# A change to a kernel

A Trainium2 kernel in Tile. Each change is traced through the code before it is run; then its result is given, and at the end why.

## The inputs

From the reference program:

~~~python
D_MODEL = 1024
BATCH = 1
SEQ = 1024
DEPTH = 1
CHUNK = 64
HEAD_DIM = 64
MIX_WIDTH = D_MODEL
A_HEADS = (MIX_WIDTH // 2) // HEAD_DIM
A_KV_HEADS = 2
A_GROUP = A_HEADS // A_KV_HEADS
A_WINDOW = 128
A_BAND_CHUNKS = -(-A_WINDOW // CHUNK) + 1
B_HEADS = (MIX_WIDTH - A_HEADS * HEAD_DIM) // HEAD_DIM
B_LEFT_CHUNKS = 8
B_BAND_CHUNKS = B_LEFT_CHUNKS + 1
B_MAX_REL = 128
D_FF = 4 * D_MODEL
EPS = 1e-6
NEG_INF = -1e30
QA_W = A_HEADS * HEAD_DIM
KA_W = A_KV_HEADS * HEAD_DIM
QB_W = B_HEADS * HEAD_DIM
PROJ_W = QA_W + 2 * KA_W + 3 * QB_W
kernel_name = "hybrid_swa_sink_chunk_relpos_block"
_drawn_inputs = setup_inputs
def setup_inputs(seed: int = 0) -> dict:
    key = jax.random.key(seed)
    ks = jax.random.split(key, 13)
    f32 = jnp.float32
    def nrm(k, shape, scale):
        return jax.random.normal(k, shape, f32) * scale
    return {
        "x": nrm(ks[0], (BATCH, SEQ, D_MODEL), 1.0),
        "norm1_g": 1.0 + nrm(ks[1], (DEPTH, D_MODEL), 0.02),
        "w_in": nrm(ks[2], (DEPTH, D_MODEL, PROJ_W), D_MODEL ** -0.5),
        "sinks_a": nrm(ks[3], (DEPTH, A_HEADS), 0.5),
        "rel_bias_b": nrm(ks[4], (DEPTH, B_HEADS, 2 * B_MAX_REL + 1), 0.1),
        "out_norm_a_g": 1.0 + nrm(ks[5], (DEPTH, QA_W), 0.02),
        "out_norm_b_g": 1.0 + nrm(ks[6], (DEPTH, QB_W), 0.02),
        "w_out": nrm(ks[7], (DEPTH, MIX_WIDTH, D_MODEL), MIX_WIDTH ** -0.5),
        "norm2_g": 1.0 + nrm(ks[8], (DEPTH, D_MODEL), 0.02),
        "w_ff1": nrm(ks[9], (DEPTH, D_MODEL, D_FF), D_MODEL ** -0.5),
        "w_ff2": nrm(ks[10], (DEPTH, D_FF, D_MODEL), D_FF ** -0.5),
        "final_norm_g": 1.0 + nrm(ks[11], (D_MODEL,), 0.02),
    }
def setup_inputs(seed=0):
    import zlib
    import numpy as np
    out = dict(_drawn_inputs(seed))
    spreads = {}
    factors = {'out_norm_a_g': 5.267, 'out_norm_b_g': 5.081, 'norm2_g': 3.961, 'final_norm_g': 2.823}
    for name, (base, spread) in spreads.items():
        noise = np.random.default_rng([zlib.crc32(name.encode()), seed]).standard_normal(out[name].shape)
        drawn = base * np.exp(spread * noise) if base else spread * noise
        out[name] = __import__('jax').numpy.asarray(drawn.astype(out[name].dtype))
    for name, factor in factors.items():
        out[name] = (out[name] * factor).astype(out[name].dtype)
    return out
~~~

## The kernel

This version passes the check below. Parts that the changes do not touch are left out, as marked.

~~~python
from contextlib import ExitStack
import concourse.bass as bass
import concourse.tile as tile
from concourse import mybir
from concourse._compat import with_exitstack
from concourse.masks import make_identity
F32 = mybir.dt.float32
F32R = mybir.dt.float32r
AF = mybir.ActivationFunctionType
ALU = mybir.AluOpType
PSUM = bass.MemoryType.PSUM
DRAM = bass.MemoryType.DRAM
P = 128
SEQ = 1024
D = 1024
NK = D // P
TB = SEQ // P
HALF = 512
DFF = 4096
NF = DFF // P
HD = 64
EPS = 1e-6
NEG = -1e30
BIG = 3e38
QA0, KA0, VA0, QB0, KB0, VB0 = 0, 512, 640, 768, 1280, 1792
NPAGES = 35
# ... lines 27 to 34 stand in the diff
    ctx: ExitStack,
    tc: tile.TileContext,
    x: bass.AP,
    xT: bass.AP,
    norm1_g: bass.AP,
    w_in: bass.AP,
    sinks: bass.AP,
    relb: bass.AP,
    dist: bass.AP,
# ... lines 44 to 50 left out
):
    nc = tc.nc
    cp = ctx.enter_context(tc.tile_pool(name="cp", bufs=1))
    main = ctx.enter_context(tc.tile_pool(name="main", bufs=1))
    small = ctx.enter_context(tc.tile_pool(name="small", bufs=4))
    dp = ctx.enter_context(tc.tile_pool(name="dp", bufs=1, space=DRAM))
    def f(ap):
        return ap.bitcast(F32)
    def page(shape, name, dt=F32R):
        return main.tile(shape, dt, tag="pg", bufs=NPAGES, name=name)
    def stage(shape, name):
        return main.tile(shape, F32, tag="ws", bufs=3, name=name)
    ident = cp.tile([P, P], F32, name="ident")
    make_identity(nc, ident)
    ones = cp.tile([P, 1], F32, name="ones")
    nc.vector.memset(ones, 1.0)
    eps4 = cp.tile([P, 1], F32, name="eps4")
    nc.vector.memset(eps4, EPS / 4)
    nsink = cp.tile([P, 8], F32, name="nsink")
    psink = cp.tile([P, 8], F32, name="psink")
    ogc = cp.tile([P, 8], F32, name="ogc")
    g1c = cp.tile([P, 8], F32, name="g1c")
# ... lines 73 to 78 stand in the diff
            if pe_order["last"] is not None:
                dep = mybir.DependencyInfo(mybir.DependencyClass.NoSync, mybir.DependencyReason.DATA)
                tc.add_manual_dep(ins.ins, pe_order["last"], dep, reason="program order")
            pe_order["last"] = ins.ins.name
    def matmul(*args, **kw):
        pe(nc.tensor.matmul(*args, **kw))
    def transpose(*args):
        pe(nc.tensor.transpose(*args))
    def split_l(engine, lo, full, hi):
        engine.tensor_tensor(lo, full, f(hi), ALU.subtract)
    def rstd(ss, n, width, name, r=None):
        if r is None:
            r = small.tile([P, width], F32, tag=f"rs{width}", name=f"r_{name}")
        u = small.tile([P, width], F32, tag=f"ru{width}", name=f"u_{name}")
        w = small.tile([P, width], F32, tag=f"rw{width}", name=f"w_{name}")
        q = small.tile([P, width], F32, tag=f"rq{width}", name=f"q_{name}")
        nc.scalar.activation(u, ss, AF.Sqrt, bias=eps4, scale=1.0 / (4 * n))
        nc.vector.tensor_scalar(w, ss, 1.0 / (4 * n), EPS / 4, ALU.mult, ALU.add)
        nc.vector.reciprocal(q, u)
        nc.vector.tensor_tensor(w, w, q, ALU.mult)
        nc.vector.tensor_tensor(w, w, u, ALU.add)
        nc.vector.reciprocal(r, w)
        return r
    def mm3(ps, a, b, start, stop):
# ... lines 103 to 119 stand in the diff
    sp_ = ExitStack()
    sp = sp_.enter_context(tc.tile_pool(name="sp", bufs=1))
    sps = sp_.enter_context(tc.tile_pool(name="sps", bufs=1, space=PSUM))
    r1 = cp.tile([P, TB], F32, name="r1")
# ... lines 124 to 147 stand in the diff
        nc.scalar.activation(R1[:, t * HALF : (t + 1) * HALF], tp, AF.Copy)
    def project(acc, w, t, ks=range(NK)):
# ... lines 150 to 161 stand in the diff
            nc.vector.tensor_tensor(f(st[:, 1]), acc, R1[:, c], ALU.mult)
        nc.scalar.activation(st[:, 0], f(st[:, 1]), AF.Copy)
        if kind[0] == "q":
            split_l(low_engine, st[:, 1], f(st[:, 1]), st[:, 0])
            for s in range(2):
                flip = s if kind == "q" else int(kind[1])
                for hl in range(2):
                    half = hl ^ flip
                    nc.sync.dma_start(f(dst[s][half * HD : (half + 1) * HD, c]), f(st[s * HD : (s + 1) * HD, hl]))
        else:
            split_l(low_engine, dst[2][:, c], f(st[:, 1]), st[:, 0])
            for s in range(2):
                for rep in range(2):
                    nc.sync.dma_start(f(dst[s][rep * HD : (rep + 1) * HD, c]), f(st[s * HD : (s + 1) * HD, 0]))
    def turn_v(st, name, dst, t, psum, tag, bufs):
        tp = psum.tile([P, 4, 2, HD], F32, tag=tag, bufs=bufs, name=f"vt_{name}_{t}")
        for b in range(4):
            transpose(tp[:, b].rearrange("p a c -> p (a c)"), f(st[:, 0, b * P : (b + 1) * P]), ident)
# ... lines 180 to 210 stand in the diff
    dbase = at.tile([P, 2 * P], F32, name="dbase")
    padF = [at.tile([P, 2, 2 * P], F32R, name=f"padF{i}") for i in range(1)]
    padL = [at.tile([P, 2, 2 * P], F32R, name=f"padL{i}") for i in range(2)]
    for T in padF:
        nc.gpsimd.memset(f(T[:, :, P:]), 0.0)
# ... lines 216 to 238 stand in the diff
    def scores(kind, i, Q, K, flip, S):
        k0, n = window(kind, i)
        if n > 512:
            parts = [(S[:, 0, :320], 0, 320), (S[:, 1, :320], 320, 320)]
        else:
            w = max(n, 2 * P)
            parts = [(S[:, 0, :w], 0, w)]
        low = slice(flip * HD, (flip + 1) * HD)
        for hl in range(2):
# ... lines 248 to 264 left out
    def stats(name):
        return [small.tile([P, 4], F32, tag=t, name=f"{t}_{name}") for t in ("nm", "sm", "rc")]
# ... lines 267 to 270 left out
    class Pair:
        def __init__(self, kind, j, Q, K, V, y=None):
            self.kind, self.j, self.Q, self.K, self.V, self.y = kind, j, Q, K, V, y
            self.m = j if kind == "A" else 4 + j
            self.bias, self.out = [], {}
        def biases(self):
            if self.bias:
                return self.bias
            for s in range(2):
                h = 2 * self.j + s
                b = at.tile([P, 5 * P], F32, tag="bias", bufs=2, name=f"b_{self.kind}{h}")
                if self.kind == "A":
                    nc.gpsimd.tensor_scalar(b[:, : 2 * P], dbase, 2.0 ** -(h + 1), None, ALU.mult)
                else:
                    nc.sync.dma_start(b, relb[h])
                    nc.gpsimd.memset(b[:HD, 5 * P - HD :], NEG)
                    nc.gpsimd.memset(b[HD:, :HD], NEG)
                self.bias.append(b)
            return self.bias
        def rows(self, t):
            if t not in self.out:
                self.out[t] = (
                    at.tile([P, HALF], F32, tag="Y", bufs=2, name=f"Y{self.m}_{t}"),
                    at.tile([P, HALF], F32, tag="yc", bufs=1, name=f"yc{self.m}_{t}"),
                )
            return self.out[t]
        def finish(self, t):
            Y, yc = self.out[t]
            c = slice(t * HALF, (t + 1) * HALF)
            if self.j == 0 and t == 0:
                sq[self.kind] = page([P, SEQ], f"sq{self.kind}", F32)
# ... lines 302 to 307 stand in the diff
            if self.y is None:
                nc.sync.dma_start(yd[self.m, :, c], Y)
            else:
                split_y(self.y, c, Y, self.m)
    class UnitA:
        def __init__(self, pair, i0):
            self.pair, self.i0, self.name = pair, i0, f"A{pair.j}_{i0}"
            self.first = [lambda s=s: self.score(s) for s in range(2)]
            self.second = [lambda: self.turn(0), lambda: self.turn(1), lambda: self.apply(0), lambda: self.apply(1)]
            self.P = {}
            self.T = {}
            self.banks = [[x for x in ((i0 - 1, (0,)), (i0 + 1, (1,))) if x[0] >= 0], [(i0, (0, 1))]]
        def score(self, s):
            p, j = self.pair, self.pair.j
# ... lines 322 to 328 stand in the diff
            for b in range(2):
                c = slice(2 * s + b, 2 * s + b + 1)
                self.P[b, s] = exponentials(
                    "A", self.i0 + b, p.biases()[s], nsink[:, h : h + 1],
                    self.S[:, s, b : b + 1], pt[:, b * 2 * P : (b + 1) * 2 * P], self.nm[:, c], self.sm[:, c],
                )
            if s == 0:
                return
            es = small.tile([P, 2, 2], F32, tag="es", name=f"es_{self.name}")
            sink = psink[:, 2 * j : 2 * j + 2].unsqueeze(2).to_broadcast([P, 2, 2])
            nc.vector.tensor_tensor(es, self.nm.rearrange("p (a b) -> p a b", a=2), sink, ALU.add)
            nc.scalar.activation(es, es, AF.Exp)
            nc.vector.tensor_tensor(self.sm, self.sm, es.rearrange("p a b -> p (a b)"), ALU.add)
            nc.vector.reciprocal(self.rc, self.sm)
            for (b, s), (k0, n, q) in self.P.items():
                engine = nc.gpsimd if (b, s) in POOL_NORM else nc.vector
                engine.tensor_scalar(q[:, :n], q[:, :n], self.rc[:, 2 * s + b : 2 * s + b + 1], None, ALU.mult)
        def turn(self, u):
            tp = aps.tile([P, HALF], F32, tag="w", bufs=3, name=f"pt_{self.name}_{u}")
            T = self.T[u] = at.tile([P, 2, HALF], F32R, tag="PT", bufs=2, name=f"T_{self.name}_{u}")
            col = 0
            for kb, qs in self.banks[u]:
                for b in qs:
                    for s in range(2):
                        k0, _, q = self.P[b, s]
                        transpose(tp[:, col : col + P], q[:, (kb - k0) * P : (kb - k0 + 1) * P], ident)
                        col += P
            split_transposed(tp[:, :col], T, 0, col)
        def apply(self, u):
            p = self.pair
            if u == 0:
                self.av = aps.tile([P, 2, 2, P], F32, tag="av", bufs=1, name=f"av_{self.name}")
            av = self.av.rearrange("p a b c -> p (a b c)")
            col = 0
            for n, (kb, qs) in enumerate(self.banks[u]):
                w = 2 * P * len(qs)
                for hl in range(2):
                    matmul(
                        av[:, qs[0] * 2 * P : qs[0] * 2 * P + w], p.V[kb // 4][:, kb % 4, p.j // 2],
                        self.T[u][:, hl, col : col + w],
                        start=u == 0 and n == 0 and hl == 0, stop=u == 1 and hl == 1, skip_group_check=True,
                    )
                col += w
            if u == 0:
                return
            ym, yc = p.rows(self.i0 // 4)
            c = slice(self.i0 % 4 * P, (self.i0 % 4 + 2) * P)
            v = lambda a: a.rearrange("p (a b) -> p a b", a=2)
            for s in range(2):
                row = slice(s * HD, (s + 1) * HD)
                nc.scalar.activation(v(yc[row, c]), self.av[HD:, :, s, :], AF.Copy)
                nc.vector.tensor_tensor(v(ym[row, c]), self.av[:HD, :, s, :], v(yc[row, c]), ALU.add)
            if self.i0 % 4 == 2:
                p.finish(self.i0 // 4)
    class UnitB:
        def __init__(self, pair, s, t):
            self.pair, self.s, self.t, self.h = pair, s, t, 2 * pair.j + s
            self.i0, self.name = 4 * t, f"B{self.h}_{t}"
            self.kbs = list(range(max(0, self.i0 - 4), self.i0 + 4))
            self.first = [lambda b=b: self.score(b) for b in range(4)]
            self.second = [lambda n=n: self.step(n) for n in range(len(self.kbs) + 1)]
            self.P = {}
            self.T = {}
        def score(self, b):
            p, h = self.pair, self.h
            if b == 0:
# ... lines 395 to 401 stand in the diff
            )
            nc.vector.reciprocal(self.rc[:, c], self.sm[:, c])
            nc.vector.tensor_scalar(q[:, :n], q[:, :n], self.rc[:, c], None, ALU.mult)
        def step(self, n):
            if n < len(self.kbs):
                self.turn(self.kbs[n])
            if n > 0:
                self.apply(self.kbs[n - 1])
        def span(self, kb):
            return range(max(kb, self.i0), min(kb + 4, self.i0 + 3) + 1)
        def turn(self, kb):
            qs = self.span(kb)
            w = len(qs) * P
            tp = aps.tile([P, HALF], F32, tag="w", bufs=3, name=f"pt_{self.name}_{kb}")
            for n, i in enumerate(qs):
                k0, _, q = self.P[i]
                transpose(tp[:, n * P : (n + 1) * P], q[:, (kb - k0) * P : (kb - k0 + 1) * P], ident)
            c0 = (qs[0] - self.i0) * P
            if w == P:
                front = c0 == 0
                pads = padF if front else padL
                T = pads[pad_count[front] % len(pads)]
                pad_count[front] += 1
                lo = 0 if front else P
                c0 -= lo
                split_transposed(tp[:, :w], T, lo, lo + P)
                w = 2 * P
            else:
                T = at.tile([P, 2, HALF], F32R, tag="PT", bufs=2, name=f"T_{self.name}_{kb}")
                split_transposed(tp[:, :w], T, 0, w)
            self.T[kb] = (T, c0, w)
        def apply(self, kb):
            p = self.pair
            first, last = kb == self.kbs[0], kb == self.kbs[-1]
            if first:
                self.av = aps.tile([P, HALF], F32, tag="av", bufs=1, name=f"av_{self.name}")
            T, c0, w = self.T[kb]
            for hl in range(2):
                matmul(
                    self.av[:, c0 : c0 + w], p.V[kb // 4][:, kb % 4, self.s], T[:, hl, :w],
                    start=first and hl == 0, stop=last and hl == 1, skip_group_check=True,
                )
            if not last:
                return
            ym, yc = p.rows(self.t)
            row = slice(self.s * HD, (self.s + 1) * HD)
# ... lines 448 to 454 stand in the diff
        nc.scalar.activation(y[0][:, c], src, AF.Copy, scale=gain)
        nc.vector.scalar_tensor_tensor(y[1][:, c], src, gain, f(y[0][:, c]), ALU.mult, ALU.subtract)
    def group_rstd(kind, psum, tag, bufs, r):
        ps = psum.tile([P, TB], F32, tag=tag, bufs=bufs, name=f"ss_{kind}")
        for tb in range(TB):
            matmul(ps[:, tb : tb + 1], sq[kind][:, tb * P : (tb + 1) * P], ones, start=True, stop=True)
        return rstd(ps, HALF, TB, f"g{kind}", r)
    nc.scalar.dma_start(dbase, dist)
    nc.scalar.dma_start(ogc, og)
    nc.scalar.dma_start(psink, sinks.partition_broadcast(P))
    nc.vector.tensor_scalar(nsink, psink, -1.0, None, ALU.mult)
    def load_y(m):
        st = stage([P, SEQ], f"sty{m}")
        nc.sync.dma_start(st, yd[m])
        y = [page([P, SEQ], f"y{hl}_{m}") for hl in range(2)]
        split_y(y, slice(0, SEQ), st, m)
        return y
    def out_weight(m):
        return load_weight(w_out[m * P : (m + 1) * P, :], [P, D], f"o{m}", pool)
    hres = []
    def out_proj(ys, ws, rr, tb, dh, psum, tag, bufs, name):
        c = slice(dh * HALF, (dh + 1) * HALF)
        h = hres[tb][:, c]
        ps = psum.tile([P, HALF], F32, tag=tag, bufs=bufs, name=f"op_{name}_{tb}_{dh}")
        for q, (y, w) in enumerate(zip(ys, ws)):
            mm3(
                ps, [v[:, tb * P : (tb + 1) * P] for v in y], [v[:, c] for v in w],
                q == 0, q == 3,
            )
            if q == 3:
                nc.vector.scalar_tensor_tensor(h, ps, rr[:, tb : tb + 1], h, ALU.mult, ALU.add)
            yield
    class Filler:
# ... lines 488 to 495 stand in the diff
                    next(item[1])
                    item[2] = True
        def step(self):
            while self.queue:
                self.ready(2)
                try:
                    next(self.queue[0][1])
                    return
                except StopIteration:
                    self.queue.pop(0)
        def steps(self, n):
            self.due += n
            while self.due >= 1:
                self.due -= 1
                self.step()
# ... lines 511 to 516 left out
        for r, work in enumerate(unit.second):
# ... lines 518 to 522 left out
    def out_proj_a():
        ys, ws = [], []
        for m in range(4):
            ys.append(load_y(m))
            ws.append(out_weight(m))
        yield
        for tb in range(TB):
            hres.append(page([P, D], f"h{tb}", F32))
            nc.sync.dma_start(hres[tb], x[tb * P : (tb + 1) * P, :])
            for dh in range(2):
# ... lines 533 to 552 stand in the diff
        while len(ahead) < n and todo:
            unit, name, _ = todo.pop(0)
# ... lines 555 to 565 stand in the diff
        ahead.remove(unit)
        interleave(unit, list(look_ahead(LOOK_AHEAD if unit.name[0] == "A" else 1)), n_fill)
    fill.finish("out")
    rB = small.tile([P, TB], F32, tag="rB", bufs=1, name="rB")
    ap_.close()
    mp = ctx.enter_context(tc.tile_pool(name="mp", bufs=1, reuse_waits="tile"))
    mps = ctx.enter_context(tc.tile_pool(name="mps", bufs=1, space=PSUM, reuse_waits="tile"))
    def page2(shape, name):
        return mp.tile(shape, F32R, tag="pg2", bufs=8, name=name)
    g2b = mp.tile([P, D], F32, tag="gb", name="g2b")
    nc.sync.dma_start(g2b, norm2_g.partition_broadcast(P))
    r2 = cp.tile([P, TB], F32, name="r2")
    n2T = []
    def norm2(tb):
        h = hres[tb]
        tmp = main.tile([P, D], F32, tag="tst", bufs=2, name=f"n2_{tb}")
        nc.vector.tensor_tensor(tmp, h, g2b, ALU.mult)
        t, c = tb // 4, slice((tb % 4) * P, (tb % 4 + 1) * P)
        if tb % 4 == 0:
            new = page if t == 0 else page2
            n2T.append([[new([P, 2, HALF], f"n2T{t}{hl}{g}") for g in range(4)] for hl in range(2)])
        for g in range(2):
            tp = mps.tile([P, 4, P], F32, tag="f2", bufs=2, name=f"tp_{tb}_{g}")
            for k in range(4):
                transpose(tp[:, k, :], tmp[:, (4 * g + k) * P : (4 * g + k + 1) * P], ident)
            for q in range(2):
                hi, lo = (n2T[t][hl][2 * g + q][:, :, c] for hl in range(2))
                nc.scalar.activation(hi, tp[:, 2 * q : 2 * q + 2], AF.Copy)
                split_l(nc.vector, lo, tp[:, 2 * q : 2 * q + 2], hi)
        ss = small.tile([P, 1], F32, tag="ss", name=f"ss2_{tb}")
        junk = main.tile([P, D], F32, tag="tst", bufs=2, name=f"jk_{tb}")
        nc.scalar.activation(junk, h, AF.Square, accum_out=ss)
        nc.vector.tensor_scalar(ss, ss, 1.0 / D, EPS, ALU.mult, ALU.add)
        nc.vector.reciprocal(r2[:, tb : tb + 1], ss)
    ys, ws = [], []
    for m in range(4, 8):
        ys.append(load_y(m) if m < 7 else y7)
        ws.append(out_weight(m))
    def out_proj_b(tb):
        return [out_proj(ys, ws, rB, tb, dh, mps, "mm", 4, "B") for dh in range(2)]
    def run(steps, n=4):
        for _ in range(n):
            next(steps)
    head = out_proj_b(0) + out_proj_b(1)[:1]
# ... lines 610 to 618 stand in the diff
        for steps in out_proj_b(tb):
            run(steps)
# ... lines 621 to 627 stand in the diff
        ps = mps.tile([P, HALF], F32, tag="mm", bufs=4, name=f"f1_{fi}_{t}")
        for k in range(NK):
            n = [n2T[t][hl][k // 2][:, k % 2, :] for hl in range(2)]
            mm3(ps, (w[0][:, k], w[1][:, k]), n, k == 0, k == NK - 1)
        c = slice(t * HALF, (t + 1) * HALF)
        rl = mp.tile([P, HALF], F32, tag="rl", bufs=3, name=f"rl_{fi}_{t}")
        nc.scalar.activation(rl, ps, AF.Relu)
        nc.vector.scalar_tensor_tensor(rl, ps, 0.0, rl, ALU.max, ALU.mult)
        nc.scalar.activation(u[0][:, c], rl, AF.Copy)
        split_l(nc.vector, u[1][:, c], rl, u[0][:, c])
# ... lines 638 to 671 stand in the diff
    for g in groups:
        if pending is None:
            w1s = [w1(fi) for fi in g]
            us = [hidden(fi) for fi in g]
            for t in range(2):
                for n, fi in enumerate(g):
                    ff1(fi, t, w1s[n], us[n])
                    if (t, n) == (0, 0):
                        norm2(TB - 1)
        else:
            us = []
            for fi in g:
                w, u = w1(fi), hidden(fi)
                for t in range(2):
                    ff1(fi, t, w, u)
# ... lines 687 to 698 stand in the diff
def _lay_out(inputs):
    import numpy as np
    a = {n: np.ascontiguousarray(v) for n, v in inputs.items()}
    rel = a["rel_bias_b"][0]
    far = np.repeat(rel[:, 256:], 512, axis=1)
    ext = np.concatenate([far, rel[:, 255:0:-1]], axis=1)
    band = np.stack([ext[:, 127 - p : 127 - p + 640] for p in range(128)], axis=1)
    d = -np.abs(128 + np.arange(128)[:, None] - np.arange(256)[None, :]).astype(np.float32)
# ... lines 707 to 715 left out
def build(arrays):
    import concourse.bacc as _bacc
    nc = _bacc.Bacc("TRN2", target_bir_lowering=False, num_devices=1)
    args = [nc.dram_tensor(f"in_{n}_dram", arrays[n].shape, F32, kind="ExternalInput").ap() for n in _INS]
    args.append(nc.dram_tensor("out_0_dram", (SEQ, D), F32, kind="ExternalOutput").ap())
# ... lines 721 to 729 left out
~~~

## The check

Each version is built for the chip and then run in the instruction-level simulator with its race detector on. The run must end, and the outputs must be finite and agree with the reference within bounds. A version can fail by a data race, a semaphore race, a deadlock, NaN or inf, wrong values, a read of memory that it has not written, or a refusal by the build. The simulator fills memory that was never written with NaN and refuses most reads of bytes that still belong to an earlier tile. Tile gives a tile its slot at its first write; tiles of one tag take their slots in the order in which the code first writes them, while other ready work may be reordered; a deadlock over slots is found when the kernel is built. The race detector takes semaphore waits and drains, with what follows from them, as order. Queue order serves between TensorE's matmuls and transposes, except in the row-tile case below; on another engine it does not order a compute instruction's write after an earlier compute instruction's read, whatever the distance. It also counts as data races, when nothing orders them, two engines on one PSUM bank and 32-partition quadrant, reads included; two matmuls from different row tiles of one tiling mode into one bank and quadrant; and two Pool instructions in which different Q7 cores both read or both write the same 16 partitions, the cores being counted from each operand's start partition. A wait on an engine's compute instruction covers its earlier compute instructions. Most reads of SBUF or PSUM bytes last written under another tensor's name are refused, padding included.

## Change 1, to the kernel above

~~~diff
--- before.py
+++ after.py
@@ -27,8 +27,9 @@
 FG = 2
 LOOK_AHEAD = 2
 START_FILL = 3
-A_FILL = 6
-B_FILL = (8, 16)
+A_FILL = 7
+B_FILL = (10, 15)
+LAST_FILL = ((9, 9), (13, 12))
 POOL_NORM = ((1, 0), (1, 1))
 @with_exitstack
 def kernel_body(
@@ -73,6 +74,14 @@
     nc.scalar.dma_start(g1c, norm1_g)
     warm = cp.tile([P, 1], F32, name="warm")
     nc.scalar.activation(warm, eps4, AF.Sqrt)
+    last_load = [None]
+    def load(dst, src, mark=False):
+        ins = nc.sync.dma_start(dst, src)
+        if last_load[0] is not None:
+            dep = mybir.DependencyInfo(mybir.DependencyClass.NoSync, mybir.DependencyReason.DATA)
+            tc.add_manual_dep(ins.ins, last_load[0], dep, reason="program order")
+        if mark:
+            last_load[0] = ins.ins.name
     pe_order = {"on": False, "last": None}
     def pe(ins):
         if pe_order["on"]:
@@ -103,17 +112,22 @@
         matmul(ps, a[0], b[0], start=start, stop=False)
         matmul(ps, a[0], b[1], start=False, stop=False)
         matmul(ps, a[1], b[0], start=False, stop=stop)
-    def load_weight(src, shape, name, low_engine, parts=1, between=()):
+    def load_weight(src, shape, name, low_engine, cuts=1, pieces=1):
         st = stage(shape, f"st_{name}")
         w = [page(shape, f"w{hl}_{name}") for hl in range(2)]
-        n = shape[1] // parts
-        for i in range(parts):
-            c = slice(i * n, (i + 1) * n)
-            nc.sync.dma_start(st[:, c], src[:, c])
-            nc.scalar.activation(w[0][:, c], st[:, c], AF.Copy)
-            split_l(low_engine, w[1][:, c], st[:, c], w[0][:, c])
-            if i < len(between):
-                between[i]()
+        def steps():
+            n = shape[1] // cuts
+            for i in range(0, shape[1], n):
+                load(st[:, i : i + n], src[:, i : i + n])
+                for j in range(i, i + n, n // pieces):
+                    c = slice(j, j + n // pieces)
+                    nc.scalar.activation(w[0][:, c], st[:, c], AF.Copy)
+                    split_l(low_engine, w[1][:, c], st[:, c], w[0][:, c])
+                yield
+        if cuts > 1:
+            return w, steps()
+        for _ in steps():
+            pass
         return w
     yd = dp.tile([8, P, SEQ], F32, name="yd")
     ap_ = ExitStack()
@@ -124,24 +138,25 @@
     R1 = page([P, SEQ], "R1", F32)
     xT_src = xT.rearrange("(k p) s -> p k s", p=P)
     nT = [[[page([P, 2, HALF], f"nT{t}{hl}{g}") for g in range(4)] for hl in range(2)] for t in range(2)]
-    def load_xT(t, g):
-        xs = sp.tile([P, 2, HALF], F32, tag="xs", bufs=6, name=f"xs{t}{g}")
-        for k in range(2):
-            nc.sync.dma_start(xs[:, k], xT_src[:, 2 * g + k, t * HALF : (t + 1) * HALF])
-        for k in range(2):
-            gain = g1c[:, 2 * g + k : 2 * g + k + 1]
-            hi = nT[t][0][g][:, k]
-            nc.scalar.activation(hi, xs[:, k], AF.Copy, scale=gain)
-            nc.vector.scalar_tensor_tensor(nT[t][1][g][:, k], xs[:, k], gain, f(hi), ALU.mult, ALU.subtract)
+    xs = {}
+    def load_xT(t, k):
+        if k % 2 == 0:
+            xs[t] = sp.tile([P, 2, HALF], F32, tag="xs", bufs=6, name=f"xs{t}{k // 2}")
+        src = xs[t][:, k % 2]
+        nc.sync.dma_start(src, xT_src[:, k, t * HALF : (t + 1) * HALF])
+        gain = g1c[:, k : k + 1]
+        hi, lo = (nT[t][hl][k // 2][:, k % 2] for hl in range(2))
+        nc.scalar.activation(hi, src, AF.Copy, scale=gain)
+        nc.vector.scalar_tensor_tensor(lo, src, gain, f(hi), ALU.mult, ALU.subtract)
     def token_scales(t):
         ss = small.tile([P, 4], F32, tag="ss4", name=f"ss1_{t}")
         for b in range(4):
             tb = 4 * t + b
-            xs = sp.tile([P, D], F32, tag="xr", bufs=4, name=f"xr{tb}")
-            nc.sync.dma_start(xs, x[tb * P : (tb + 1) * P, :])
-            nc.scalar.activation(xs, xs, AF.Square, accum_out=ss[:, b : b + 1])
-        c = slice(4 * t, 4 * t + 4)
-        rstd(ss, D, 4, f"n1_{t}", r1[:, c])
+            xr = sp.tile([P, D], F32, tag="xr", bufs=4, name=f"xr{tb}")
+            load(xr, x[tb * P : (tb + 1) * P, :], True)
+            nc.scalar.activation(xr, xr, AF.Square, accum_out=ss[:, b : b + 1])
+        rstd(ss, D, 4, f"n1_{t}", r1[:, 4 * t : 4 * t + 4])
+    def scales_along(t):
         tp = sps.tile([P, HALF], F32, tag="r", bufs=2, name=f"r1_{t}")
         for b in range(4):
             transpose(tp[:, b * P : (b + 1) * P], r1[:, 4 * t + b : 4 * t + b + 1].to_broadcast([P, P]), ident)
@@ -150,12 +165,15 @@
         for k in ks:
             n = [nT[t][hl][k // 2][:, k % 2, :] for hl in range(2)]
             mm3(acc, (w[0][:, k], w[1][:, k]), n, k == 0, k == NK - 1)
-    def place(acc, kind, name, dst, t, psum, tag, bufs, low_engine):
-        st = main.tile([P, 2, HALF], F32R, tag="tst", bufs=2, name=f"ts_{name}_{t}")
+    def place(acc, kind, name, dst, t, low_engine):
+        if name == "vA":
+            st = page([P, 2, HALF], f"ts_{name}_{t}")
+        else:
+            st = main.tile([P, 2, HALF], F32R, tag="tst", bufs=2, name=f"ts_{name}_{t}")
         c = slice(t * HALF, (t + 1) * HALF)
         if kind == "v":
             nc.vector.tensor_tensor(f(st[:, 0]), acc, R1[:, c], ALU.mult)
-            return lambda: turn_v(st, name, dst, t, psum, tag, bufs)
+            return lambda *where: turn_v(st, name, dst, t, *where)
         if kind[0] == "q":
             nc.vector.scalar_tensor_tensor(f(st[:, 1]), acc, HD**-0.5, R1[:, c], ALU.mult, ALU.mult)
         else:
@@ -180,31 +198,75 @@
         hi = dst[t][:, :, :, :HD]
         nc.scalar.activation(hi, tp, AF.Copy)
         split_l(nc.vector, dst[t][:, :, :, HD:], tp, hi)
-    def proj_weight(c0, name, low_engine, *parts):
-        return load_weight(w_in[:, c0 : c0 + P].rearrange("(k p) c -> p k c", p=P), [P, NK, P], name, low_engine, *parts)
+    def proj_weight(c0, name, low_engine, *cuts):
+        return load_weight(w_in[:, c0 : c0 + P].rearrange("(k p) c -> p k c", p=P), [P, NK, P], name, low_engine, *cuts)
     def new_q(name):
         return [page([P, SEQ], f"Q{name}{s}") for s in range(2)]
     def new_k(name):
         return [page([P, SEQ], f"K{name}{s}") for s in range(3)]
     def new_v(name):
         return [page([P, 4, 2, 2 * HD], f"V{name}{t}") for t in range(2)]
+    def in_proj(c0, kind, name, dst, new):
+        w = proj_weight(c0, name, nc.gpsimd)
+        yield
+        later = None
+        for t in range(2):
+            acc = aps.tile([P, HALF], F32, tag="w", bufs=3, name=f"ip_{name}_{t}")
+            for k in range(NK):
+                project(acc, w, t, (k,))
+                if k == 2 and later:
+                    later(aps, "w", 3)
+                if k == NK - 1:
+                    if t == 0:
+                        dst.extend(new(name))
+                    later = place(acc, kind, name, dst, t, nc.gpsimd)
+                yield
+        if later:
+            yield
+            yield
+            later(aps, "w", 3)
     dve, pool = nc.vector, nc.gpsimd
     KA, VA, Q = new_k("A"), new_v("A"), new_q("A0")
     first = [("k", KA0, "kA", KA), ("q0", QA0, "qA0", Q), ("v", VA0, "vA", VA)]
-    wts = [proj_weight(KA0, "kA", dve, 2, (lambda: load_xT(0, 0), lambda: load_xT(0, 1)))]
-    wts.append(proj_weight(QA0, "qA0", pool, 2, (lambda: load_xT(0, 2), lambda: load_xT(0, 3))))
-    wts.append(proj_weight(VA0, "vA", pool))
-    for g in range(4):
-        load_xT(1, g)
+    def load_steps(plan):
+        for work in plan:
+            if isinstance(work, int):
+                load_xT(0, work)
+            else:
+                next(work)
+    pe_order["on"] = True
+    wk, k_steps = proj_weight(KA0, "kA", dve, 4)
+    wq, q_steps = proj_weight(QA0, "qA0", pool, 2)
+    load_steps([0, k_steps, 1, k_steps, 2, 3, k_steps, q_steps, 4, 5, k_steps, 6, q_steps, 7])
+    wts = [wk, wq, proj_weight(VA0, "vA", pool)]
     token_scales(0)
+    for k in range(NK):
+        load_xT(1, k)
     token_scales(1)
-    for t in range(2):
-        for (kind, c0, name, dst), w in zip(first, wts):
-            acc = sps.tile([P, HALF], F32, tag="ip", bufs=6, name=f"ip_{name}_{t}")
-            project(acc, w, t)
-            later = place(acc, kind, name, dst, t, sps, "r", 2, nc.vector)
-            if later:
-                later()
+    def first_acc(n, t):
+        return sps.tile([P, HALF], F32, tag="ip", bufs=6, name=f"ip_{first[n][2]}_{t}")
+    def first_place(n, t, acc):
+        kind, _, name, dst = first[n]
+        return place(acc, kind, name, dst, t, nc.vector)
+    accs = [first_acc(n, 0) for n in range(3)]
+    for n, ks in ((0, range(6)), (1, range(4)), (0, (6, 7)), (1, range(4, 8)), (2, range(8))):
+        project(accs[n], wts[n], 0, ks)
+    scales_along(0)
+    turns = [first_place(n, 0, accs[n]) for n in range(3)]
+    accs = [first_acc(n, 1) for n in range(3)]
+    project(accs[0], wts[0], 1)
+    project(accs[1], wts[1], 1)
+    Qs = [Q, [], [], []]
+    ahead_A1 = in_proj(QA0 + P, "q0", "qA1", Qs[1], new_q)
+    next(ahead_A1)
+    project(accs[2], wts[2], 1, (0, 1))
+    turns[2](sps, "r", 2)
+    project(accs[2], wts[2], 1, (2, 3))
+    scales_along(1)
+    first_place(0, 1, accs[0])
+    first_place(1, 1, accs[1])
+    project(accs[2], wts[2], 1, range(4, NK))
+    turn_last = first_place(2, 1, accs[2])
     sp_.close()
     aps = ap_.enter_context(tc.tile_pool(name="aps", bufs=1, space=PSUM, reuse_waits="tile"))
     at = ap_.enter_context(tc.tile_pool(name="at", bufs=1, reuse_waits="tile"))
@@ -216,23 +278,6 @@
     for T in padL:
         nc.gpsimd.memset(f(T[:, :, :P]), 0.0)
     pad_count = [0, 0]
-    def in_proj(c0, kind, name, dst):
-        w = proj_weight(c0, name, nc.gpsimd)
-        yield
-        later = None
-        for t in range(2):
-            acc = aps.tile([P, HALF], F32, tag="w", bufs=3, name=f"ip_{name}_{t}")
-            for k in range(NK):
-                project(acc, w, t, (k,))
-                if k == 2 and later:
-                    later()
-                if k == NK - 1:
-                    later = place(acc, kind, name, dst, t, aps, "w", 3, nc.gpsimd)
-                yield
-        if later:
-            yield
-            yield
-            later()
     def window(kind, i):
         nb = min(i, 1 if kind == "A" else 4) + 1
         return i - nb + 1, nb * P
@@ -302,6 +347,9 @@
             acc = sq[self.kind][:, c]
             if self.j == 0:
                 nc.gpsimd.tensor_tensor(acc, Y, Y, ALU.mult)
+            elif self.m == 7 and t == 1:
+                nc.scalar.activation(yc, Y, AF.Square)
+                nc.vector.tensor_tensor(acc, acc, yc, ALU.add)
             else:
                 nc.gpsimd.tensor_tensor(yc, Y, Y, ALU.mult)
                 nc.gpsimd.tensor_tensor(acc, acc, yc, ALU.add)
@@ -322,7 +370,7 @@
             if s == 0:
                 self.nm, self.sm, self.rc = stats(self.name)
                 self.S = aps.tile([P, 2, 2, 2 * P], F32, tag="S", bufs=2, name=f"S_{self.name}")
-            pt = at.tile([P, 5 * P], F32, tag="P", bufs=7, name=f"P_{self.name}_{s}")
+            pt = at.tile([P, 5 * P], F32, tag="P", bufs=5, name=f"P_{self.name}_{s}")
             h = 2 * j + s
             for b in range(2):
                 scores("A", self.i0 + b, p.Q[s], (p.K[j // 2], p.K[2]), j // 2, self.S[:, s, b : b + 1])
@@ -395,7 +443,7 @@
                 self.nm, self.sm, self.rc = stats(self.name)
             c = slice(b, b + 1)
             S = aps.tile([P, 2, 512], F32, tag="S", bufs=2, name=f"S_{self.name}_{b}")
-            pt = at.tile([P, 5 * P], F32, tag="P", bufs=7, name=f"P_{self.name}_{b}")
+            pt = at.tile([P, 5 * P], F32, tag="P", bufs=5, name=f"P_{self.name}_{b}")
             scores("B", self.i0 + b, p.Q[self.s], (p.K[self.s], p.K[2]), self.s, S)
             k0, n, q = self.P[self.i0 + b] = exponentials(
                 "B", self.i0 + b, p.biases()[self.s], BIG, S, pt, self.nm[:, c], self.sm[:, c],
@@ -448,7 +496,8 @@
             nc.scalar.activation(ym[row], self.av[:HD], AF.Copy)
             nc.scalar.activation(yc[row], self.av[HD:], AF.Copy)
             if self.s:
-                nc.gpsimd.tensor_tensor(ym, ym, yc, ALU.add)
+                engine = nc.vector if p.m == 7 and self.t == 1 else nc.gpsimd
+                engine.tensor_tensor(ym, ym, yc, ALU.add)
                 p.finish(self.t)
     def split_y(y, c, src, m):
         gain = ogc[:, m : m + 1]
@@ -488,8 +537,8 @@
         def __init__(self):
             self.queue = []
             self.due = 0.0
-        def add(self, name, work):
-            self.queue.append([name, work, False])
+        def add(self, name, work, started=False):
+            self.queue.append([name, work, started])
         def ready(self, n):
             for item in self.queue[:n]:
                 if not item[2]:
@@ -533,20 +582,20 @@
                 yield from out_proj(ys, ws, rA, tb, dh, aps, "w", 3, "A")
     fill = Filler()
     units = []
-    Qs = [Q] + [new_q(f"A{j}") for j in range(1, 4)]
+    fill.add("A1", ahead_A1, True)
     for j in range(4):
-        if j:
-            fill.add(f"A{j}", in_proj(QA0 + j * P, f"q{j // 2}", f"qA{j}", Qs[j]))
+        if j > 1:
+            fill.add(f"A{j}", in_proj(QA0 + j * P, f"q{j // 2}", f"qA{j}", Qs[j], new_q))
         pair = Pair("A", j, Qs[j], KA, VA)
         units += [(UnitA(pair, i0), f"A{j}", A_FILL) for i0 in range(0, TB, 2)]
     y7 = [page([P, SEQ], f"y{hl}_7") for hl in range(2)]
     for j in range(4):
-        Q, K, V = new_q(f"B{j}"), new_k(f"B{j}"), new_v(f"B{j}")
-        fill.add(f"B{j}", in_proj(KB0 + j * P, "k", f"kB{j}", K))
-        fill.add(f"B{j}", in_proj(QB0 + j * P, "q", f"qB{j}", Q))
-        fill.add(f"B{j}", in_proj(VB0 + j * P, "v", f"vB{j}", V))
+        Q, K, V = [], [], []
+        fill.add(f"B{j}", in_proj(KB0 + j * P, "k", f"kB{j}", K, new_k))
+        fill.add(f"B{j}", in_proj(QB0 + j * P, "q", f"qB{j}", Q, new_q))
+        fill.add(f"B{j}", in_proj(VB0 + j * P, "v", f"vB{j}", V, new_v))
         pair = Pair("B", j, Q, K, V, y7 if j == 3 else None)
-        units += [(UnitB(pair, s, t), f"B{j}", B_FILL[t]) for t in range(2) for s in range(2)]
+        units += [(UnitB(pair, s, t), f"B{j}", B_FILL[t] if j < 3 else LAST_FILL[t][s]) for t in range(2) for s in range(2)]
     fill.add("out", out_proj_a())
     ahead = []
     def look_ahead(n):
@@ -555,11 +604,12 @@
             fill.finish(name)
             ahead.append(unit)
             yield from unit.first
-    pe_order["on"] = True
     todo = list(units)
-    for piece in look_ahead(LOOK_AHEAD):
+    for n, piece in enumerate(look_ahead(LOOK_AHEAD)):
         piece()
         fill.steps(START_FILL)
+        if n == 1:
+            turn_last(aps, "w", 3)
     for unit, name, n_fill in units:
         if unit.name == "B2_0":
             rA = group_rstd("A", aps, "w", 3, None)
@@ -610,9 +660,8 @@
     for steps in head:
         run(steps, 3)
     group_rstd("B", mps, "f2", 2, rB)
-    for steps in head[:2]:
+    for steps in head:
         run(steps, 1)
-    run(head[2], 1)
     run(out_proj_b(1)[1])
     norm2(0)
     for tb in range(2, TB):
@@ -621,7 +670,7 @@
         norm2(tb - 1)
     def w1(fi):
         src = w_ff1[:, fi * P : (fi + 1) * P].rearrange("(k p) c -> p k c", p=P)
-        return load_weight(src, [P, NK, P], f"f1_{fi}", pool)
+        return load_weight(src, [P, NK, P], f"f1_{fi}", pool, 1, 2)
     def hidden(fi):
         return [page([P, SEQ], f"u{hl}_{fi}") for hl in range(2)]
     def ff1(fi, t, w, u):
@@ -638,34 +687,51 @@
     def w2(fi):
         return load_weight(w_ff2[fi * P : (fi + 1) * P, :], [P, D], f"f2_{fi}", pool)
     gfb = []
-    def ff2(us, ws, last):
-        n = len(us)
+    def ff2(us, ws):
+        for tb in range(TB):
+            ps = mps.tile([P, 2, HALF], F32, tag="f2", bufs=2, name=f"f2_{tb}")
+            for dh in range(2):
+                ff2_block(ps[:, dh], us, ws, tb, slice(dh * HALF, (dh + 1) * HALF))
+            h = hres[tb]
+            nc.vector.scalar_tensor_tensor(
+                h, ps.rearrange("p a b -> p (a b)"), r2[:, tb : tb + 1], h, ALU.mult, ALU.add
+            )
+    def ff2_block(ps, us, ws, tb, c):
+        for q, (u, w) in enumerate(zip(us, ws)):
+            mm3(
+                ps, [v[:, tb * P : (tb + 1) * P] for v in u], [v[:, c] for v in w],
+                q == 0, q == len(us) - 1,
+            )
+    def ff2_final(us, ws):
         for tb in range(TB):
             h = hres[tb]
-            r = r2[:, tb : tb + 1]
-            name = f"{tb}_{last}"
-            ps = mps.tile([P, 2, HALF], F32, tag="f2", bufs=2, name=f"f2_{name}")
+            tmp = main.tile([P, D], F32, tag="tst", bufs=2, name=f"fo_{tb}")
+            base = eps4
+            cuts = [0, 512, 1024] if tb < TB - 1 else [0, 512, 768, 1024]
+            for n, (lo, hi) in enumerate(zip(cuts, cuts[1:])):
+                c = slice(lo, hi)
+                ps = mps.tile([P, hi - lo], F32, tag="mm", bufs=4, name=f"fl_{tb}_{n}")
+                ff2_block(ps, us, ws, tb, c)
+                nc.vector.scalar_tensor_tensor(h[:, c], ps, r2[:, tb : tb + 1], h[:, c], ALU.mult, ALU.add)
+                ss = small.tile([P, 1], F32, tag="ssf", bufs=6, name=f"ssf_{tb}_{n}")
+                nc.scalar.activation(tmp[:, c], h[:, c], AF.Square, accum_out=ss)
+                nc.vector.tensor_tensor(h[:, c], h[:, c], gfb[0][:, c], ALU.mult)
+                if hi < D:
+                    part = small.tile([P, 1], F32, tag="bsf", bufs=4, name=f"bsf_{tb}_{n}")
+                    nc.vector.tensor_scalar(part, ss, 1.0 / (4 * D), base, ALU.mult, ALU.add)
+                    base = part
+            u, w, q, r = (small.tile([P, 1], F32, tag=f"{t}f", name=f"{t}f_{tb}") for t in "uwqr")
+            nc.scalar.activation(u, ss, AF.Sqrt, bias=base, scale=1.0 / (4 * D))
+            nc.vector.tensor_scalar(w, ss, 1.0 / (4 * D), base, ALU.mult, ALU.add)
+            nc.vector.reciprocal(q, u)
+            nc.vector.scalar_tensor_tensor(w, w, q, u, ALU.mult, ALU.add)
+            nc.vector.reciprocal(r, w)
             for dh in range(2):
                 c = slice(dh * HALF, (dh + 1) * HALF)
-                for q, (u, w) in enumerate(zip(us, ws)):
-                    mm3(
-                        ps[:, dh], [v[:, tb * P : (tb + 1) * P] for v in u], [v[:, c] for v in w],
-                        q == 0, q == n - 1,
-                    )
-            if not last:
-                nc.vector.scalar_tensor_tensor(h, ps.rearrange("p a b -> p (a b)"), r, h, ALU.mult, ALU.add)
-                continue
-            ss = small.tile([P, 2], F32, tag="ssf", name=f"ssf_{tb}")
-            tmp = main.tile([P, D], F32, tag="tst", bufs=2, name=f"fo_{tb}")
-            for dh in range(2):
-                c = slice(dh * HALF, (dh + 1) * HALF)
-                nc.vector.scalar_tensor_tensor(h[:, c], ps[:, dh], r, h[:, c], ALU.mult, ALU.add)
-                nc.scalar.activation(tmp[:, c], h[:, c], AF.Square, accum_out=ss[:, dh : dh + 1])
-            nc.vector.tensor_tensor(ss[:, :1], ss[:, :1], ss[:, 1:], ALU.add)
-            rf = rstd(ss[:, :1], D, 1, f"nf_{tb}")
-            for dh in range(2):
-                c = slice(dh * HALF, (dh + 1) * HALF)
-                nc.vector.scalar_tensor_tensor(tmp[:, c], h[:, c], rf, gfb[0][:, c], ALU.mult, ALU.mult)
+                if dh:
+                    nc.scalar.activation(tmp[:, c], h[:, c], AF.Copy, scale=r)
+                else:
+                    nc.vector.tensor_scalar(tmp[:, c], h[:, c], r, None, ALU.mult)
                 nc.sync.dma_start(out[tb * P : (tb + 1) * P, c], tmp[:, c])
     groups = [range(g, g + FG) for g in range(0, NF - 4, FG)] + [range(NF - 4, NF)]
     pending = None
@@ -687,12 +753,12 @@
                 us.append(u)
         ws = [w2(fi) for fi in g]
         if pending:
-            ff2(*pending, False)
+            ff2(*pending)
         pending = (us, ws)
         if g is groups[0]:
             gfb.append(mp.tile([P, D], F32, tag="gb", name="gfb"))
             nc.sync.dma_start(gfb[0], final_g.partition_broadcast(P))
-    ff2(*pending, True)
+    ff2_final(*pending)
 _INS = [
     "x", "xT", "norm1_g", "w_in", "sinks_a", "relb", "dist", "og", "w_out", "norm2_g", "w_ff1", "w_ff2", "final_norm_g",
 ]
~~~

### Trace

1. Hunks, in order.
- Constants: `A_FILL` 6 to 7, `B_FILL` to (10, 15), new `LAST_FILL`.
- New `load` helper: NoSync edge to the last marked load.
- `load_weight`: becomes a generator when cuts > 1, with pieces inside a cut.
- `load_xT`: one k per call, tag "xs" (6).
- `token_scales` split from `scales_along` (PSUM tag "r", 2).
- `place`: `ts_vA_*` moves from tag "tst" to tag "pg".
- `in_proj` moves up and takes `new`; Q/K/V pages are made at t == 0.
- First phase rewritten, `pe_order["on"] = True` set before it.
- `finish`: m == 7, t == 1 on ScalarE and VectorE.
- `pt` tag "P": bufs 7 to 5, in UnitA and in UnitB.
- Final add of pair 7 on VectorE.
- `Filler.add(started)`; Q/K/V lists; `turn_last` at n == 1.
- Norm head loop merged; `w1` with 2 pieces.
- `ff2` split; `ff2_final` uses tag "mm" (4), and tags ssf, bsf, uf, wf, qf, rf.

2. `load`: is any edge backward? `last_load[0]` always names an instruction traced earlier, on the same queue. Data waits remain Tile's own. No cycle arises from it.

3. Load plan: `[0, k_steps, 1, k_steps, 2, 3, k_steps, q_steps, 4, 5, k_steps, 6, q_steps, 7]` has k_steps 4 times and q_steps 2 times, matching cuts 4 and 2. With n = 2 for kA, i = 0, 2, 4, 6 covers all eight k; qA0 with n = 4 covers 0 and 4. Every xT index 0..7 appears once, even before odd, so `xs[t]` exists. Each written weight byte precedes its matmul. For `w1`, n = 8, n // pieces = 4: j = 0, 4. Complete.

4. First projections. kA runs 0..5 then 6, 7; qA0 runs 0..3 then 4..7; vA 0..7. Start falls at k == 0 and stop at k == 7, each acc in its own bank. "ip" 6 plus "r" 2 is 8 banks. R1's half t is written by `scales_along(t)` before `first_place(n, t)`. V's half 0 is turned by `turns[2](sps, "r", 2)`, half 1 by `turn_last(aps, "w", 3)` at n == 1.

5. Is `VA[1]` written before it is read? It holds blocks 4..7, first applied by unit A0_4, long after the second start piece. `in_proj` names `aps`, which is bound only later; `next(ahead_A1)` stops at its first yield, before `aps` is touched. That closes.

6. Pages in the first phase: nT 16, weights 6, R1 1, K 3, Q 2, `ts_vA_0` 1, qA1 weights 2, VA[0] 1, `ts_vA_1` 1 = 33 with no release at all, against 35. No stall there.

7. Pages later, taking the unit's fill as `n_fill` steps in all (the lines of `interleave` are left out): at about step 98 qB1's weights reach 35. The scores of A3_6 are traced two units early, in A3_2, and release KA and QA3 before qB1's matmuls at step 114. The pressure is real, but a release earlier in program order covers it.

8. Tag "P", now 5 slots. How many are live at once? UnitA writes 2 per unit (`P_..._s`), UnitB writes 4 (`P_..._b`). They are read by the transposes of `turn`, and only then released. In A's steady state, units u, u+1, u+2 hold 2 + 2 + 2 = 6. The sixth waits for `turn(1)` of u. The scores' matmuls need only an S slot (one S per A unit, bufs 2), so TensorE can still reach `turn(1)`. No cycle in the A phase.

9. The change from A to B. The loop calls `look_ahead(LOOK_AHEAD if unit.name[0] == "A" else 1)` with LOOK_AHEAD = 2.
- At A3_4: ahead is [A3_6]; B0_0 is added, with 4 pieces. Live: A3_4 2, A3_6 2, B0_0's first 1 = 5. Its pieces 1 and 2 follow A3_4's `turn(1)`. Its piece 3 has its S but waits for A3_6's P.
- At A3_6: ahead is [B0_0]; the name begins with "A", so B1_0 (head 1, t = 0) is added too, 4 more pieces. All are built by `list(...)` for this interleave call, before B0_0's own work.

10. Run A3_6 by hand at its best. Its `turn(1)` frees its 2 slots. B0_0 then holds 4 (P_B0_0_0..3). One slot is left, and P_B1_0_0 takes it. P_B1_0_1 needs a release of a B0_0 tile, since tiles of one tag are written in code order. B0_0's first release needs `transpose(tp..., q...)` in `turn(0)`, which belongs to `B0_0.second`, traced only in the next loop trip.

11. Does TensorE get that far? Each B piece takes its own `S = aps.tile([P, 2, 512], F32, tag="S", bufs=2)`.
- B1_0 piece 1: matmuls fill S slot a; its exponentials have no pt slot, so S stays held.
- B1_0 piece 2: fills slot b; likewise held.
- B1_0 piece 3: its matmuls need an S slot, so they wait for piece 1's exponentials.
The body of `exponentials` is left out; its arguments are S and pt, it returns the q later transposed, and S cannot be done with before pt is written from it.

12. Could B0_0's transposes go ahead of piece 3's matmuls? `pe_order["on"]` is True, and `pe` gives every matmul and transpose an edge to the previous one. So B0_0 `turn(0)` stands behind B1_0 piece 3. The cycle: piece 3's matmul → S slot → piece 1's exponentials → P slot → B0_0's transpose → piece 3's matmul.

13. Does the count agree with the passing code? With 7: B0_0's 4 plus 3 of B1_0; pieces 0, 1, 2 complete, piece 3 takes a free S and merely waits for P. TensorE goes on to `turn(0)`, which releases it. With 6, piece 2 holds one S and piece 3 the other: still free. With 5 there is one S too few. The threshold falls exactly between.

14. Can the spacing of pieces in `interleave` avoid it? Any placement inside A3_6's trip precedes B0_0's transposes. Dropping or deferring pieces would, but they cannot be dropped: the unit's P dictionary needs them all.

15. Remaining places. In `finish` for m == 7, yc and acc are SBUF tiles, with ScalarE Square and VectorE add legal. In `ff2_final`, "mm" 4 plus "f2" 2 × 2 banks is 8; `base` is eps4 and then the parts, so the last sum is mean/4 + eps/4. The `scalar_tensor_tensor(w, w, q, u)` gives w/u + u, and its reciprocal is the same Newton form as in `rstd`. The multiplication by gfb comes after Square reads h. "ssf" 6 and "bsf" 4 cover three pieces. Values look right.

16. Weighing: values, PSUM banks and first writes close. The reduced "P" tag closes a cycle with "S" and the TensorE program order at the step from A3_6 to B0_0, whatever the timing. It should be found over slots while the kernel is built. The main doubt is the unseen `interleave` and `exponentials`. The forecast is a deadlock.

Verdict before the run: it deadlocks (chance of passing: 9 in 100).

### Result

The version deadlocked.

~~~text
DeadlockException: Deadlock detected!
Tile b_B2_2498 (needed by I-2499, InstDMACopy from kernel.py::330) is waiting for a slot of tag 'bias' of pool 'at' (bufs=2); all of that tag's slots are held by b_B0_1908, b_B1_1912.
Tile st_kB3_2785 (needed by I-2788, InstDMACopy from kernel.py::79) is waiting for a slot of tag 'ws' of pool 'main' (bufs=3); all of that tag's slots are held by st_kB2_2156, st_qB2_2366, st_vB2_2569.
Tile P_B1_0_1_2032 (needed by I-2035, InstCustomDveAnt from kernel.py::307) is waiting for a slot of tag 'P' of pool 'at' (bufs=5); all of that tag's slots are held by P_B0_0_0_1905, P_B0_0_1_1932, P_B0_0_2_1951, P_B0_0_3_1988, P_B1_0_0_2013.
Tile S_B1_0_3_2083 (needed by I-2085, InstMatmult from kernel.py::93) is waiting for a slot of tag 'S' of pool 'aps' (bufs=2); all of that tag's slots are held by S_B1_0_1_2031, S_B1_0_2_2050.
Tile w1_kB2_2158 (needed by I-2161, InstTensorTensor from kernel.py::97) is waiting for a slot of tag 'pg' of pool 'main' (bufs=35); all of that tag's slots are held by KkB00_1193, KkB01_1194, KkB02_1195, KkB10_1837, KkB11_1838, KkB12_1839, QqB00_1408, QqB01_1409, QqB10_2064, QqB11_2065, R1_90, VvB00_1615, VvB01_1616, nT000_91, nT001_92, nT002_93, nT003_94, nT010_95, nT011_96, nT012_97, nT013_98, nT100_99, nT101_100, nT102_101, nT103_102, nT110_103, nT111_104, nT112_105, nT113_106, sqA_778, w0_kB2_2157, w0_qB1_1749, w0_vB1_1970, w1_qB1_1750, w1_vB1_1971.
If the tiles on a line above must be live at the same time, raise bufs= for their tag or give some of them another tag.
  line 793, in kernel: nc = build(arrays)
  line 787, in build: with tile.TileContext(nc, schedule_with_timeline_sim=True) as tc:
~~~

## Trying a fix

Steps 9 to 12 found this fault. `P_B1_0_1` lacks a fifth-slot successor: four B0_0 tiles and `P_B1_0_0` fill tag 'P' (bufs=5), while `S_B1_0_1` and `S_B1_0_2` keep `S_B1_0_3` waiting. Restoring seven slots in both `pt` lines cures it.

~~~diff
--- before.py
+++ after.py
@@ -371,5 +371,5 @@
                 self.nm, self.sm, self.rc = stats(self.name)
                 self.S = aps.tile([P, 2, 2, 2 * P], F32, tag="S", bufs=2, name=f"S_{self.name}")
-            pt = at.tile([P, 5 * P], F32, tag="P", bufs=5, name=f"P_{self.name}_{s}")
+            pt = at.tile([P, 5 * P], F32, tag="P", bufs=7, name=f"P_{self.name}_{s}")
             h = 2 * j + s
             for b in range(2):
@@ -444,5 +444,5 @@
             c = slice(b, b + 1)
             S = aps.tile([P, 2, 512], F32, tag="S", bufs=2, name=f"S_{self.name}_{b}")
-            pt = at.tile([P, 5 * P], F32, tag="P", bufs=5, name=f"P_{self.name}_{b}")
+            pt = at.tile([P, 5 * P], F32, tag="P", bufs=7, name=f"P_{self.name}_{b}")
             scores("B", self.i0 + b, p.Q[self.s], (p.K[self.s], p.K[2]), self.s, S)
             k0, n, q = self.P[self.i0 + b] = exponentials(
~~~

B0_0's four tiles leave three slots for B1_0, so only its piece 3 waits for P and TensorE reaches B0_0's transposes. Two slots add 5120 bytes per partition, but the passing version held seven, and the new `small` tags add little. The `bias`, `ws` and `pg` waits look like consequences: qB1's weights free pages once TensorE moves. The main risk is page pressure or a race that the build stop hid. Chance of passing: 77 in 100.

The patched version passed the check.

The run confirms that 7 slots in both `pt` lines remove the deadlock for the check; the patched version was not run on a chip. The patch cures the fault and gives up the change's cut of tag "P"; the rest of change 1 stays. By step 13's count 6 slots would also do. "lacks a fifth-slot successor" is wrong: five tiles hold the five slots, and `P_B1_0_1` is the sixth. No other printed place needs mending.

## Why change 1 failed

A slot of a tag is freed only when every access of its tile is done, and `pe` orders each matmul and transpose after the one traced before it. A transpose or matmul traced later than a matmul that waits for a slot therefore cannot free anything for it. The first rule is Tile's, the second is in the code. The look-ahead and the two S slots are as before; the seven P slots protected these lines.

On a chip. The build stops while the instructions are being ordered, so no program exists and nothing reaches a chip.

The trace in hindsight. The forecast was right, and steps 9 to 13 decided it. The message and the run of the patched version with 7 slots bear out the threshold of step 13 at 5 and 7.

Steps 7, 10 and 14 leaned on the unseen `interleave`, and step 11 on the unseen `exponentials`. The message settles step 11: the S tiles are still held. Step 7's page figures were a guess about pace, but the patched version passed with `NPAGES` and the other waiting tags unchanged, so the 'bias', 'ws' and 'pg' lines were consequences of the one cycle.

To carry over. When a change cuts the slots of a tag in a kernel that traces units ahead under a forced TensorE order, count the live tiles wherever units are traced ahead, the switch between unit kinds included. Then check whether every matmul and transpose traced before the releasing transposes can still get the slots it needs, while the blocked pieces hold theirs.
